# A change to a kernel

A Trainium2 kernel in raw Bass for eight cores. Each change is traced through the code before it is run; then its result is given, and at the end why.

## The inputs

From the reference program:

~~~python
D_MODEL = 1024
BATCH = 16
SEQ = 2048
DEPTH = 2
DEC_BATCH = 8
DEC_SEQ = 64
PAST_LEN = 4096
CHUNK = 64
W_A = D_MODEL
W_B = D_MODEL
W_C = D_MODEL
CONV_A = 3
CONV_B = 31
MLP_CHUNK = 128
C_GROUPS = 8
C_GROUP_DIM = W_C // C_GROUPS
N_BRANCH = 3
EPS = 1e-6
SPLITS = [W_A, W_A, W_A, W_A, 2 * W_B, W_B, W_C, W_C, W_C, D_MODEL, D_MODEL, D_MODEL]
PROJ_DIM = sum(SPLITS)
SPLIT_IDX = [int(i) for i in np.cumsum(SPLITS)[:-1]]
kernel_name = "parallel_conv_gmlp_stream_step"
def setup_inputs(seed: int = 0) -> dict:
    key = jax.random.key(seed)
    ks = jax.random.split(key, 20)
    nrm = lambda k, s: jax.random.normal(k, s, jnp.float32)
    return {
        "x_prompt": nrm(ks[0], (BATCH, SEQ, D_MODEL)),
        "x_sample": nrm(ks[1], (DEC_BATCH, DEC_SEQ, D_MODEL)),
        "cache_conv_a": nrm(ks[2], (DEPTH, DEC_BATCH, CONV_A - 1, W_A)),
        "cache_conv_b": nrm(ks[3], (DEPTH, DEC_BATCH, CONV_B - 1, W_B)),
        "norm_g": 1.0 + 0.05 * nrm(ks[4], (DEPTH, D_MODEL)),
        "w_in": nrm(ks[5], (DEPTH, D_MODEL, PROJ_DIM)) * D_MODEL ** -0.5,
        "conv_a_w": nrm(ks[6], (DEPTH, CONV_A, W_A)) * CONV_A ** -0.5,
        "conv_b_w": nrm(ks[7], (DEPTH, CONV_B, W_B)) * CONV_B ** -0.5,
        "conv_b_b": 0.02 * nrm(ks[8], (DEPTH, W_B)),
        "ln_b_g": 1.0 + 0.05 * nrm(ks[9], (DEPTH, W_B)),
        "ln_b_b": 0.02 * nrm(ks[10], (DEPTH, W_B)),
        "ln_c_g": 1.0 + 0.05 * nrm(ks[11], (DEPTH, W_C)),
        "ln_c_b": 0.02 * nrm(ks[12], (DEPTH, W_C)),
        "w_s": nrm(ks[13], (DEPTH, C_GROUPS, MLP_CHUNK, MLP_CHUNK)) * MLP_CHUNK ** -0.5,
        "b_s": 1.0 + 0.1 * nrm(ks[14], (DEPTH, C_GROUPS, MLP_CHUNK)),
        "gate_b": 0.02 * nrm(ks[15], (DEPTH, N_BRANCH, D_MODEL)),
        "w_branch": nrm(ks[16], (DEPTH, N_BRANCH, W_A, D_MODEL)) * W_A ** -0.5,
        "w_out": nrm(ks[17], (DEPTH, D_MODEL, D_MODEL)) * D_MODEL ** -0.5,
        "final_g": 1.0 + 0.05 * nrm(ks[18], (D_MODEL,)),
    }
~~~

## The kernel

This version passes the check below. Parts that the changes do not touch are left out, as marked.

~~~python
import numpy as np
from contextlib import ExitStack
import concourse.bass as bass
import concourse.mybir as mybir
from concourse.bass_utils import run_bass_kernel_spmd
F32 = mybir.dt.float32
BF16 = mybir.dt.bfloat16
AF = mybir.ActivationFunctionType
ALU = mybir.AluOpType
D = 1024
DEPTH = 2
EPS = 1e-6
KA = 3
KB = 31
HB = KB - 1
NSLOT = 4
NTMP = 10
# ... lines 18 to 25 stand in the diff
R_GB, R_LCG, R_CB = 8, 11, 12
NROW = 12 + KB
class Sched:
    ENG = ("pe", "act", "dve", "pool", "sp")
    def __init__(self):
        self.streams = {e: [] for e in self.ENG}
        self.count = {e: 0 for e in self.ENG}
        self.known = {e: {} for e in self.ENG}
# ... lines 34 to 37 left out
        self.fin = {}
        self.pipe = 0.0
# ... lines 40 to 56 left out
    def op(self, eng, fn, reads=(), writes=(), lane=None, cost=0.1, pipe=0.0):
        is_dma = lane is not None
        if eng in self.fill and not self.infill:
# ... lines 60 to 65 left out
        def add(tok):
            if tok is None:
                return
            key, val, src = tok
# ... lines 70 to 91 left out
        for key, val in deps.items():
# ... lines 93 to 103 left out
        for key, val in deps.items():
            if kn.get(key, 0) < val:
                kn[key] = val
                waits.append((key, val))
# ... lines 108 to 114 left out
        self.streams[eng].append((waits, fn, inc))
        return tok
    def barrier(self):
# ... lines 118 to 123 left out
        for e in self.ENG:
            waits = []
            kn = self.known[e]
            for key, val in allk.items():
                if key == e and e == "pe":
                    continue
                if kn.get(key, 0) < val:
                    kn[key] = val
                    waits.append((key, val))
            if waits:
                self.streams[e].append((waits, None, None))
# ... lines 135 to 141 left out
        assert i not in self.q
        self.q.append(i)
def tile_plan(n_seq, seq_len, samp_len):
    tiles = []
    col = 0
    for q in range(n_seq):
# ... lines 148 to 151 left out
        for i, n in enumerate(sizes):
            end = i == len(sizes) - 1
            segs = [(0, n, "p")]
# ... lines 155 to 161 left out
def build_program(n_seq, seq_len, samp_len=64):
# ... lines 163 to 165 left out
    def din(name, shape):
        return nc.dram_tensor(name, list(shape), F32, kind="ExternalInput").ap()
    def dout(name, shape):
        return nc.dram_tensor(name, list(shape), F32, kind="ExternalOutput").ap()
    xin = din("xin", (ntok * D,))
    wblk = din("wblk", (DEPTH, NBLK, 128, 4096))
# ... lines 172 to 179 left out
    nap = dout("nap", (DEPTH, n_seq, 128, 8 * (KA - 1)))
    nbp = dout("nbp", (DEPTH, n_seq, 128, 8 * HB))
    nas = dout("nas", (DEPTH, 128, 8 * (KA - 1)))
    nbs = dout("nbs", (DEPTH, 128, 8 * HB))
    nvs = dout("nvs", (DEPTH, samp_len, D))
    wall = nc.dram_tensor("wall", [DEPTH, NBLK, 128, 4096], BF16, kind="Internal").ap()
    x1 = nc.dram_tensor("x1", [ntok * D], F32, kind="Internal").ap()
    S = Sched()
    es = ExitStack()
    with es:
        def sb(name, shape, dt):
            return es.enter_context(nc.sbuf_tensor(name, list(shape), dt))
        hT = sb("hT", (128, 2, 8, 512), BF16)
        wring = sb("wring", (128, NSLOT, 4096), BF16)
        ya = sb("ya", (128, 8, 512), BF16)
        yb = sb("yb", (128, 8, 512), BF16)
        yc = sb("yc", (128, 8, 512), BF16)
        v_t = sb("v_t", (128, 4, D), BF16)
        mT = sb("mT", (128, 8, 512), BF16)
        co = sb("co", (128, 8, 512), F32)
        gluT = sb("gluT", (128, 8, HB + 512), BF16)
        xn = sb("xn", (128, 8, 512), F32)
        xr = sb("xr", (128, 4096), F32)
        pacc = sb("pacc", (128, 2, 512), F32)
        tmp_t = sb("tmp_t", (128, NTMP, 512), F32)
# ... lines 205 to 208 left out
        wsT = sb("wsT", (128, DEPTH, 8, 128), BF16)
        bias_sm = sb("bias_sm", (128, DEPTH, 8, 128), F32)
        par = sb("par_t", (128, DEPTH, 8, NROW), F32)
        hal_a = sb("hal_a", (128, 8, KA - 1), F32)
        hal_s = sb("hal_s", (128, 8, KA - 1), F32)
# ... lines 214 to 220 left out
        ps = es.enter_context(nc.psum_tensor("ps", [128, 4096], F32))
        gv = xr[:, :].rearrange("p (s n) -> p s n", s=4)
        xb = xr[:, :].rearrange("p (c n) -> p c n", c=8)
        banks = Free(8)
        tmps = Free(NTMP)
        def B(b, n, rows=128):
            return ps[0:rows, b * 512:b * 512 + n]
        def PB(b):
            return (("ps", b),)
        def TM(t):
            return (("tmp", t),)
# ... lines 232 to 238 left out
        def ACT(out, in_, func, reads, writes, **kw):
            c = 0.055 + 0.000833 * width(out)
            if "scale" in kw or "bias" in kw:
                c += 0.12
            if "accum_out" in kw:
                c += 0.2
            want = SETS.get(func)
            if func == AF.Tanh and tset[0] not in ("g", "s"):
                want = "g"
            if want is not None and want != tset[0]:
                c += 1.29
                tset[0] = want
            S.op("act", lambda e: e.activation(out=out, in_=in_, func=func, **kw), reads=reads, writes=writes, cost=c)
# ... lines 252 to 255 left out
        def TT(out, in0, in1, op, reads, writes, eng="dve"):
            S.op(eng, lambda e: e.tensor_tensor(out=out, in0=in0, in1=in1, op=op), reads=reads, writes=writes,
                 cost=ecost(eng, out, False))
        def STT(out, in0, scalar, in1, op0, op1, reads, writes):
            S.op("dve", lambda e: e.scalar_tensor_tensor(out=out, in0=in0, scalar=scalar, in1=in1, op0=op0, op1=op1),
                 reads=reads, writes=writes, cost=ecost("dve", out, not isinstance(scalar, float)))
        def TS(out, in0, s1, op0, reads, writes, s2=None, op1=None, eng="dve"):
            c = ecost(eng, out, not isinstance(s1, float))
            if op1 is None:
                S.op(eng, lambda e: e.tensor_scalar(out=out, in0=in0, scalar1=s1, scalar2=None, op0=op0),
                     reads=reads, writes=writes, cost=c)
            else:
                S.op(eng, lambda e: e.tensor_scalar(out=out, in0=in0, scalar1=s1, scalar2=s2, op0=op0, op1=op1),
                     reads=reads, writes=writes, cost=c)
        def COPY(out, in_, reads, writes, eng="dve"):
            S.op(eng, lambda e: e.tensor_copy(out=out, in_=in_), reads=reads, writes=writes, cost=0.15)
        def DMA(out, in_, reads, writes, lane, eng="sp", pipe=0.75):
            if eng != "sp":
                lane = eng + "_" + lane
            S.op(eng, lambda e: e.dma_start(out=out, in_=in_), reads=reads, writes=writes, lane=lane, cost=0.6, pipe=pipe)
# ... lines 276 to 281 left out
        def pcol(l, c, r):
            return par[:, l, c, r:r + 1]
# ... lines 284 to 287 left out
        def later(n, fn):
            dseq[0] += 1
            dues.append((now[0] + n, dseq[0], fn))
# ... lines 291 to 300 left out
        class Chain:
# ... lines 302 to 323 left out
            def finish(self):
                while not self.done:
                    if callable(self.cond) and not self.cond():
                        ok = False
                        for ch in list(chains):
                            if ch is not self and not ch.done and (not callable(ch.cond) or ch.cond()):
                                ch.step()
                                ok = True
                                break
                        assert ok, self.name
                        continue
                    self.step()
                if self in chains:
                    chains.remove(self)
# ... lines 338 to 352 left out
        def tick():
            now[0] += 1
            run_due()
            ring_pump()
            advance()
            fillers()
        def flush():
            while dues:
                now[0] += 1
                run_due()
# ... lines 363 to 366 left out
        W_PHASE = {"B1": 0, "V": 4, "M": 6, "UZ": 18, "O": 22, "A": 24, "B2": 32}
        def blk_id(key):
            return W_PHASE[key[0]] + key[1]
        raw = set()
        def emit_load(n):
            idx, l, key = plan[n]
            b = blk_id(key)
            s = n % NSLOT
# ... lines 375 to 383 stand in the diff
                if ("wall", plan[n][1], blk_id(plan[n][2])) not in S.last_w and n >= NSLOT:
                    if S.est((), (("w", n % NSLOT),)) > max(S.free["pool"], S.free["pe"]):
                        return
                emit_load(ring["next"])
                ring["next"] += 1
        def wload(idx, key):
            n = ring["use"]
            assert plan[n][0] == idx and plan[n][2] == key, (plan[n], idx, key)
            live.add(n)
            while ring["next"] <= n:
                assert ring["next"] - NSLOT not in live
                emit_load(ring["next"])
                ring["next"] += 1
            ring["use"] = n + 1
# ... lines 398 to 404 stand in the diff
            live.discard(slot_of[(idx, key)])
            ring_pump()
        def wtile(s, t, kk):
            return wring[:, s, (t * 8 + kk) * 128:(t * 8 + kk + 1) * 128]
        def proj(s, t, b, NT, rhs, reads):
            def f(e):
                ins = None
                for kk in range(8):
                    ins = e.matmul(B(b, NT), lhsT=wtile(s, t, kk), rhs=rhs(kk), start=(kk == 0), stop=(kk == 7))
# ... lines 414 to 419 left out
        def hproj(it, s, t, b, fine=False):
            h = H(it)
            NT = it["NT"]
            if fine:
                for kk in range(8):
                    def f(e, kk=kk):
                        return e.matmul(B(b, NT), lhsT=wtile(s, t, kk), rhs=hT[:, h, kk, 0:NT], start=(kk == 0),
                                        stop=(kk == 7))
                    PE(f, (("hT", h, kk), ("w", s)), PB(b), NT * 0.000422, more=(kk > 0))
                return
            proj(s, t, b, NT, lambda kk: hT[:, h, kk, 0:NT], hread(it))
        def xview(ap, it):
            c0, NT = it["col"], it["NT"]
# ... lines 433 to 446 left out
        def rms_stats(it, xt, xname, eng, ok=None):
# ... lines 448 to 467 left out
            for y in hi_lo(tmp_t[:, acc, 0:NT], TM(acc), NT, 0, eng):
                yield y
            tmps.put(acc)
            yield ("pe", (("hl", 0, 1),), ())
            yield lambda: len(banks.q) >= 3
            b = banks.get()
            bsum_mm(0, NT, b)
            lock[0] = False
            it["rb"] = b
# ... lines 477 to 502 stand in the diff
            for y in load_x(xb, "xr", xin if it["l"] == 0 else x1, None if it["l"] == 0 else "x1", it):
                yield y
        def final(it, eng):
            l, NT = it["l"], it["NT"]
            if l < DEPTH - 1:
                v = xview(x1, it)
                for c in range(8):
                    yield lambda c=c: it["o_n"] > c
                    yield ("sp", (("xr", c),), ())
# ... lines 512 to 528 left out
        def lnb(it):
            l, W = it["l"], it["cw"]
            e = "pool"
            prev = None
            for n in range(8):
# ... lines 534 to 538 left out
                if n == 0:
                    prev = (j, t)
                    continue
                yield (e, TM(t), ())
                if n == 1:
                    yield lambda: "vch" in it and it["vch"].done
                    yield (e, TM(t), ())
                    j0, t0 = prev
# ... lines 547 to 587 left out
        dq = []
        def gate(it, j):
            return j in it["co_ok"]
        def dve_chain(it, chs):
            l, W = it["l"], it["cw"]
            bk = [banks.get() for _ in chs]
            for ci, (j, ks) in enumerate(chs):
                k = ks[0]
                kw = dict(bias=pcol(l, j, R_CBB)) if k == 0 else {}
                ACT(B(bk[ci], W), glu_in(j, k, W), AF.Identity if k == 0 else AF.Copy, (("glu", j), "par"), PB(bk[ci]),
                    scale=pcol(l, j, R_CB + k), **kw)
# ... lines 599 to 649 left out
        def fill_dve():
            while dq:
                job = dq[0]
# ... lines 653 to 672 left out
        pq = []
        pp = [0]
        def pool_job(it, js):
            sh = {j: dict(lo=0, hi=KB - 1, two=False) for j in js}
            if 7 in js:
                it["sh"] = sh
            pq.append(dict(it=it, js=js, sh=sh, turn=0, adds=[]))
        def pool_over(job):
            return not job["adds"] and all(c["lo"] > c["hi"] for c in job["sh"].values())
# ... lines 682 to 688 left out
        def fill_act():
# ... lines 690 to 693 left out
            job = pq[0]
# ... lines 695 to 707 left out
            res = (("pacc", ci),) if k == 0 else (("prod", pp[0] % NPROD),)
# ... lines 709 to 718 left out
            ACT(out, glu_in(j, k, W), AF.Identity if k == 0 else AF.Copy, (("glu", j), "par"), res,
                scale=pcol(l, j, R_CB + k), **kw)
# ... lines 721 to 723 left out
        def fill_pool():
# ... lines 725 to 728 left out
            job = pq[0]
# ... lines 730 to 741 left out
            TT(out, acc, prod[:, p, 0:W], ALU.add, ares + (("prod", p),), ores, eng="pool")
            if full:
                it["fin"].append(j)
            return True
        S.fill["dve"] = fill_dve
        S.fill["act"] = fill_act
        S.fill["pool"] = fill_pool
        def conv_finish(it):
# ... lines 750 to 761 stand in the diff
        def halo_b(it, prev):
            l = it["l"]
            allg = tuple(("glu", j) for j in range(8))
            if it["first"]:
                S.op("pool", lambda e: e.memset(gluT[:, :, 0:HB], 0.0), writes=allg)
            else:
                n0 = prev["NT"]
                COPY(gluT[:, :, 0:HB], gluT[:, :, n0:n0 + HB], allg, allg, eng="pool")
            off = 0
            for (t0, n, kind) in it["segs"]:
                if kind == "s":
                    TS(gluT[:, :, off:off + HB], chal_f[:, l], 2.0, ALU.mult, ("chal",) + allg, allg, eng="pool")
                off += HB + n
        def seg_offs(it, h):
            out = []
            off = 0
            for (t0, n, kind) in it["segs"]:
# ... lines 779 to 812 stand in the diff
                            STT(gfin[:, gi, j, :], tmp_t[:, t, e0:e0 + HB], 1.0,
                                ps[:, b1 * 512 + e0:b1 * 512 + e0 + HB], ALU.add, ALU.mult, TM(t) + PB(b1),
# ... lines 815 to 832 stand in the diff
                        if gi == 0 or len(it["segs"]) > 1:
                            g = gfin[:, gi].rearrange("p a b -> p (a b)")
# ... lines 835 to 840 stand in the diff
            for (t0, n, kind) in it["segs"]:
                for c0 in range(t0, t0 + n, 128):
                    chunks.append((c0, min(128, t0 + n - c0), kind))
            it["chunks"] = chunks
            sV = [wload(idx, ("V", 0)), wload(idx, ("V", 1))]
            S0, S1, E2, MM, RR, NM = 0, 4, 8, 12, 16, 20
            SR = tuple(("st", q) for q in range(6))
            for s, (c0, rows, kind) in enumerate(chunks):
                for hf in range(2):
# ... lines 850 to 884 left out
            def stats():
                for s, (c0, rows, kind) in enumerate(chunks):
                    g = (("xr", 2 * s), ("xr", 2 * s + 1))
                    yield ("act", g, ())
                    ACT(v_t[0:rows, s, :], gv[0:rows, s, :], AF.Square, g, (("v", s), ("st", 2)),
                        scale=1.0 / 32.0, accum_out=st[0:rows, E2 + s:E2 + s + 1])
# ... lines 891 to 924 left out
        def ph_Mac(it, pr, half, keep):
            idx, NT = it["n"], it["NT"]
            j = 2 * pr + half
            s = wload(idx, ("M", 3 * pr + half))
            t0 = m_gate(it, s, 0, j, 0)
            yield
            t2 = m_gate(it, s, 1, j, 2)
            yield
            m_branch(it, s, 2, 0, t0, lambda: None)
            yield
            def add():
                TT(keep[j][0], tmp_t[:, t0, 0:NT], tmp_t[:, t2, 0:NT], ALU.add, TM(t0) + TM(t2), keep[j][1], eng="pool")
                tmps.put(t2)
                if keep[j][2] is None:
                    tmps.put(t0)
            if keep[j] is None:
                keep[j] = (tmp_t[:, t0, 0:NT], TM(t0), t0)
            m_branch(it, s, 3, 2, t2, add)
            wdone(idx, ("M", 3 * pr + half))
            yield
        def ph_Mb(it, pr, keep, eng):
            idx, NT = it["n"], it["NT"]
            s = wload(idx, ("M", 3 * pr + 2))
            for half in range(2):
                j = 2 * pr + half
# ... lines 950 to 955 stand in the diff
                    if t0 is not None:
                        tmps.put(t0)
                m_branch(it, s, 2 * half + 1, 1, t1, add)
                if half == 1:
                    wdone(idx, ("M", 3 * pr + 2))
                yield
        def ph_M(it):
            keep = [None] * 8
            for pr in range(4):
                for half in range(2):
                    for y in ph_Mac(it, pr, half, keep):
                        yield
                for y in ph_Mb(it, pr, keep, "pool"):
                    yield
        def ph_O(it, half):
            idx, NT = it["n"], it["NT"]
# ... lines 972 to 1012 left out
        def ph_UZ(it, q, pend):
            idx, NT = it["n"], it["NT"]
            s = wload(idx, ("UZ", q))
            for jj in range(2):
# ... lines 1017 to 1029 left out
                def ev1(bz=bz, tt=tt):
                    STT(B(bz, NT), tmp_t[:, tt, 0:NT], 1.0, B(bz, NT), ALU.add, ALU.mult, PB(bz) + TM(tt), PB(bz))
                    tmps.put(tt)
                def ev2(bz=bz, tu=tu):
                    TT(tmp_t[:, tu, 0:NT], B(bz, NT), tmp_t[:, tu, 0:NT], ALU.mult, PB(bz) + TM(tu), TM(tu))
                    banks.put(bz)
                later(1, ev1)
                later(2, ev2)
                if pend:
# ... lines 1039 to 1051 stand in the diff
                t1 = tmps.get()
                ACT(tmp_t[:, t1, 0:NT], B(bc, NT), AF.Copy, PB(bc), TM(t1))
                banks.put(bc)
                for (t0, n, kind, off) in offs:
                    dst = tT[:, r3, off:off + KA - 1]
                    if kind == "s":
                        COPY(dst, chal_a[:, l, j, :], ("chal",), TR, eng="pool")
                    elif it["first"]:
                        S.op("pool", lambda e, dst=dst: e.memset(dst, 0.0), writes=TR)
# ... lines 1061 to 1063 left out
                bx = banks.get()
# ... lines 1065 to 1075 left out
                def e_k(k, bx=bx, r3=r3, TR=TR, j=j):
                    if k == 0:
                        ACT(B(bx, AW), tT[:, r3, 0:AW], AF.Copy, TR + ("par",), PB(bx), scale=pcol(l, j, R_CA))
                    else:
                        STT(B(bx, AW), tT[:, r3, k:k + AW], pcol(l, j, R_CA + k), B(bx, AW), ALU.mult, ALU.add,
                            TR + ("par",) + PB(bx), PB(bx))
                later(1, e_t)
                later(2, lambda e_k=e_k: e_k(0))
                later(3, lambda e_k=e_k: e_k(1))
                later(4, lambda e_k=e_k: e_k(2))
                yield
                bb = banks.get()
                hproj(it, s, 2, bb)
# ... lines 1089 to 1095 stand in the diff
                def e_3(bb=bb, t2=t2):
                    TT(tmp_t[:, t2, 0:NT], B(bb, NT), tmp_t[:, t2, 0:NT], ALU.mult, PB(bb) + TM(t2), TM(t2))
# ... lines 1098 to 1118 stand in the diff
            offs = seg_offs(it, HB)
            for j in range(8):
                if j % 4 == 0:
                    s = wload(idx, ("B2", j // 4))
                bz = banks.get()
                hproj(it, s, j % 4, bz)
                if j % 4 == 3:
                    wdone(idx, ("B2", j // 4))
                t2 = tmps.get()
                ACT(tmp_t[:, t2, 0:NT], B(bz, NT), AF.Silu, PB(bz), TM(t2))
                banks.put(bz)
                def e_y(j=j, t2=t2):
                    for (t0, n, kind, off) in offs:
                        TT(yb[:, j, t0:t0 + n], co[:, j, off:off + n], tmp_t[:, t2, t0:t0 + n], ALU.mult,
                           TM(t2) + (("co", j),), (("yb", j),))
                    tmps.put(t2)
                    if nxt is not None:
# ... lines 1136 to 1148 stand in the diff
            DMA(lb, lcb_in[l].partition_broadcast(128), (), rl, "pl", pipe=1.5)
            yield ("sp", (), rb)
            DMA(bb, bs_in[l].partition_broadcast(128), (), rb, "pb", pipe=1.5)
            yield ("pool", rw, ())
# ... lines 1153 to 1161 stand in the diff
                def f(e, b=b, hf=hf):
                    ins = None
                    for gg in range(4):
                        g = hf * 4 + gg
                        ins = e.matmul(ps[:, b * 512 + gg * 128:b * 512 + (gg + 1) * 128],
                                       lhsT=lb[:, g * 128:(g + 1) * 128], rhs=wl[:, g * 128:(g + 1) * 128],
                                       start=True, stop=True)
                    return ins
                PE(f, rw + rl, PB(b), 0.94)
# ... lines 1171 to 1199 stand in the diff
        store_no = {}
        for n, (idx, l, key) in enumerate(plan):
            use_no.append(sum(1 for p in plan[:n] if p[1] == l and p[2] == key))
# ... lines 1203 to 1209 stand in the diff
        S.op("pool", lambda e: e.memset(st[:], 0.0), writes=tuple(("st", q) for q in range(6)))
        DMA(par[:, :, :, :].rearrange("p l c r -> p (l c r)"), par_in, (), ("par",), "pp", eng="act")
        DMA(chal_a[:, :, :, :].rearrange("p l c r -> p (l c r)"), ca_in, (), ("chal",), "pc", eng="act")
        DMA(chal_f[:, :, :, :].rearrange("p l c r -> p (l c r)"), cb_in, (), ("chal",), "pc", eng="act")
        g0 = norm(items[0], "dve", lambda: True, lambda: True)
        for _ in range(9):
            next(g0)
        ring_pump()
        hv = par[:, :, :, R_HALF:NROW].rearrange("p l c r -> p (l c) r")
        TS(hv, hv, 0.5, ALU.mult, ("par",), ("par",))
        for _ in g0:
            pass
        c0 = []
        def drive(gen):
            for _ in gen:
                tick()
        def conv_l1():
# ... lines 1227 to 1232 stand in the diff
                if ("wall", 1, b) in S.last_w:
                    continue
# ... lines 1235 to 1242 stand in the diff
            pv = items[n - 1] if n else None
            it["pv"] = pv
            nx = items[n + 1] if n + 1 < len(items) else None
            if n == 3:
# ... lines 1247 to 1279 stand in the diff
            drive(ph_UZ(it, 0, pend))
            cf = []
            if pv is not None:
                cr[0].finish()
                cf.append(Chain(final(pv, "pool"), "final%d" % pv["n"]))
                drive(ph_O(pv, 0))
                drive(ph_O(pv, 1))
            for q in range(1, 4):
# ... lines 1288 to 1298 stand in the diff
            if cn is not None:
                cn.finish()
        it = items[-1]
        cr = Chain(resid(it, lambda: True), "res")
        NT = it["NT"]
        keep = [(xn[:, j, 0:NT], (("xn", j),), None) for j in range(8)]
        for j in range(8):
            drive(ph_Mac(it, j // 2, j % 2, keep))
# ... lines 1307 to 1309 left out
        for pr in range(4):
# ... lines 1311 to 1325 left out
        def emit(eng_handle, name):
            for waits, fn, inc in S.streams[name]:
                for key, val in waits:
                    eng_handle.wait_ge(sems[key], val)
# ... lines 1330 to 1334 left out
        def _(e):
            emit(e, "pe")
        @block.scalar
        def _(e):
            emit(e, "act")
        @block.vector
        def _(e):
            emit(e, "dve")
        @block.gpsimd
        def _(e):
            emit(e, "pool")
        @block.sync
        def _(e):
            emit(e, "sp")
    return nc
N_CORES = 8
# ... lines 1351 to 1379 left out
def make_in_maps(inputs, n_cores, n_seq):
# ... lines 1381 to 1389 left out
    par = np.concatenate([
# ... lines 1391 to 1393 left out
    shared = dict(
        wblk=weight_blocks(f(inputs["w_in"]), f(inputs["w_branch"]), f(inputs["w_out"])),
        par=f(par.reshape(128, -1)),
# ... lines 1397 to 1409 left out
def kernel(**inputs):
    xp = np.asarray(inputs["x_prompt"])
    batch, seq, _ = xp.shape
# ... lines 1413 to 1416 left out
    res = run_bass_kernel_spmd(nc, maps, core_ids=list(range(N_CORES)))
    R = res.results
# ... lines 1419 to 1431 left out
    nap = np.concatenate([rows_of(r["nap"], KA - 1) for r in R], axis=1)
    nbp = np.concatenate([rows_of(r["nbp"], HB) for r in R], axis=1)
    nas = np.stack([rows_of(r["nas"], KA - 1) for r in R], axis=1)
# ... lines 1435 to 1437 left out
    return tuple(np.ascontiguousarray(o, dtype=np.float32) for o in outs)
~~~

## The check

Each version is built for the chip and then run in the instruction-level simulator with its race detector on. The run must end, and the outputs must be finite and agree with the reference within bounds. A version can fail by a data race, a semaphore race, a deadlock, NaN or inf, wrong values, a read of memory that it has not written, or a refusal by the build. The simulator fills memory that was never written with NaN and refuses most reads of bytes that still belong to an earlier tile. The race detector takes semaphore waits and drains, with what follows from them, as order. Queue order serves between TensorE's matmuls and transposes, except in the row-tile case below; on another engine it does not order a compute instruction's write after an earlier compute instruction's read, whatever the distance. It also counts as data races, when nothing orders them, two engines on one PSUM bank and 32-partition quadrant, reads included; two matmuls from different row tiles of one tiling mode into one bank and quadrant; and two Pool instructions in which different Q7 cores both read or both write the same 16 partitions, the cores being counted from each operand's start partition. A wait on an engine's compute instruction covers its earlier compute instructions. Most reads of SBUF or PSUM bytes last written under another tensor's name are refused, padding included.

## Change 1, to the kernel above

~~~diff
--- before.py
+++ after.py
@@ -18,8 +18,10 @@
 NPROD = 4
 NBLK = 34
 TPREP = 1
-PATF = (2, 1, 0)
-PATL = (2, 1, 0)
+B2AT = 6
+VAT = 2
+PATF = (0,)
+PATL = (2, 1, 3)
 CROOM = -1.0
 R_CBB, R_LBG, R_LBB, R_CA, R_NG, R_FG = 0, 1, 2, 3, 6, 7
 R_HALF = 8
@@ -375,9 +377,9 @@
             if ("wall", l, b) not in S.last_w:
                 raw.add(n)
                 gate = (("xn", 7 if n else 1),) if n < NSLOT else ()
-                DMA(wring[:, s, :], wblk[l, b], gate, (("w", s),), "w%d" % s, eng="pool", pipe=6.6)
+                DMA(wring[:, s, :], wblk[l, b], gate, (("w", s),), "w%d" % s, eng="pool", pipe=7.2)
             else:
-                DMA(wring[:, s, :], wall[l, b], (("wall", l, b), ("wh", l, b)), (("w", s),), "w%d" % s, pipe=2.95)
+                DMA(wring[:, s, :], wall[l, b], (("wall", l, b), ("wh", l, b)), (("w", s),), "w%d" % s, pipe=3.03)
         def ring_pump():
             while ring["next"] < len(plan) and ring["next"] < ring["use"] + NSLOT and ring["next"] - NSLOT not in live:
                 n = ring["next"]
@@ -398,7 +400,7 @@
             l, b = plan[n][1], blk_id(key)
             if n in raw and ("wall", l, b) not in S.last_w and use_no[n] >= store_no[b]:
                 DMA(wall[l, b], wring[:, n % NSLOT, :], (("w", n % NSLOT),), (("wall", l, b),), "ws%d" % (n % NSLOT),
-                    pipe=2.95)
+                    pipe=3.03)
             slot_of[(idx, key)] = n
             return n % NSLOT
         def wdone(idx, key):
@@ -477,26 +479,29 @@
             yield ("act", PB(b), ())
             ACT(B(b, NT), B(b, NT), AF.Ln, PB(b) + ("epsc",), PB(b), bias=epsc[:, 0:1])
             ACT(B(b, NT), B(b, NT), AF.Exp, PB(b), PB(b), scale=-0.5)
-        def load_x(dst, dname, src, res, it):
+        def load_x(dst, dname, src, res, it, ok=None):
             v = xview(src, it)
             NT = it["NT"]
             for c in range(8):
                 rd = () if res is None else ((res, it["t"], c),)
+                if ok is not None:
+                    yield lambda c=c: ok(c)
                 yield ("sp", rd, ((dname, c),))
                 DMA(dst[:, c, 0:NT], v[:, c, :], rd, ((dname, c),), "%sl%d" % (dname, c))
-        def norm(it, eng, ok, okm):
+        def norm(it, eng, ok, okm, okl=None, src=None):
             l, NT, h = it["l"], it["NT"], H(it)
-            for y in load_x(xn, "xn", xin if l == 0 else x1, None if l == 0 else "x1", it):
+            xt, xname = src or (xn, "xn")
+            for y in load_x(xt, xname, xin if l == 0 else x1, None if l == 0 else "x1", it, okl):
                 yield y
             yield okm
-            for y in rms_stats(it, xn, "xn", eng):
+            for y in rms_stats(it, xt, xname, eng):
                 yield y
             b = it["rb"]
             yield ok
             for c in range(8):
-                yield ("dve", (("xn", c),) + PB(b), (("hT", h, c),))
-                STT(hT[:, h, c, 0:NT], xn[:, c, 0:NT], pcol(l, c, R_NG), B(b, NT), ALU.mult, ALU.mult,
-                    (("xn", c), "par") + PB(b), (("hT", h, c),))
+                yield ("dve", ((xname, c),) + PB(b), (("hT", h, c),))
+                STT(hT[:, h, c, 0:NT], xt[:, c, 0:NT], pcol(l, c, R_NG), B(b, NT), ALU.mult, ALU.mult,
+                    ((xname, c), "par") + PB(b), (("hT", h, c),))
             banks.put(b)
         def resid(it, ok):
             yield ok
@@ -750,12 +755,14 @@
             n = 0
             S.infill = True
             forced[0] = True
-            while dq or pq:
+            def left():
+                return any(job["it"] is it for job in dq) or any(job["it"] is it and not pool_over(job) for job in pq)
+            while left():
                 if dq and S.free["dve"] <= S.free["pool"] + 0.5 and fill_dve():
                     continue
                 if fill_pool() or fill_act() or fill_dve():
                     continue
-                assert not (dq or pq), (dq, pq, len(banks.q))
+                assert not left(), len(banks.q)
             S.infill = False
             forced[0] = False
             return n
@@ -779,34 +786,41 @@
                 out.append((t0, n, kind, off))
                 off += h + n
             return out
-        def ph_B1(it, prev):
-            l, idx, NT = it["l"], it["n"], it["NT"]
-            halo_b(it, prev)
+        def b1_init(it, prev):
             it["cw"] = conv_w(it)
             it["fin"] = []
             it["m_done"] = False
-            if prev is None:
-                it["co_ok"] = set(range(8))
-            else:
-                it["co_ok"] = set()
-            s = None
-            for j in range(8):
-                if j % 2 == 0:
-                    s = wload(idx, ("B1", j // 2))
+            it["co_ok"] = set(range(8)) if prev is None else set()
+        def b1_jobs(it, j):
+            if j == 1:
+                dq.append(dict(it=it, chs=[(0, list(range(KB))), (1, list(range(KB)))]))
+            elif j == 3:
+                pool_job(it, (2, 3))
+            elif j == 5:
+                dq.append(dict(it=it, chs=[(4, list(range(KB))), (5, list(range(KB)))]))
+            elif j == 7:
+                pool_job(it, (6, 7))
+                dq.append(dict(it=it, chs=None))
+                it["lnb"] = Chain(lnb(it), "lnb%d" % it["n"])
+        def b1_block(it, q, s, done, aside=False):
+            NT = it["NT"]
+            for j in (2 * q, 2 * q + 1):
                 b1 = banks.get()
-                hproj(it, s, (j % 2) * 2, b1, fine=(idx == 0 and j == 0))
+                hproj(it, s, (j % 2) * 2, b1, fine=(it["n"] == 0 and j == 0))
                 yield
                 b2 = banks.get()
                 hproj(it, s, (j % 2) * 2 + 1, b2)
-                if j % 2 == 1:
-                    wdone(idx, ("B1", j // 2))
+                if j % 2 == 1 and done is not None:
+                    wdone(*done)
                 t = tmps.get()
                 ACT(tmp_t[:, t, 0:NT], B(b2, NT), AF.Tanh, PB(b2), TM(t), scale=0.5)
                 banks.put(b2)
                 def ev(j=j, b1=b1, t=t):
                     for (t0, n, kind, off) in seg_offs(it, HB):
-                        STT(gluT[:, j, off + HB:off + HB + n], tmp_t[:, t, t0:t0 + n], 1.0,
-                            ps[:, b1 * 512 + t0:b1 * 512 + t0 + n], ALU.add, ALU.mult, TM(t) + PB(b1), (("glu", j),))
+                        dst = yb[:, j, t0:t0 + n] if aside else gluT[:, j, off + HB:off + HB + n]
+                        STT(dst, tmp_t[:, t, t0:t0 + n], 1.0,
+                            ps[:, b1 * 512 + t0:b1 * 512 + t0 + n], ALU.add, ALU.mult, TM(t) + PB(b1),
+                            (("yb" if aside else "glu", j),))
                         if it["end"]:
                             gi = 0 if kind == "p" else 1
                             e0 = t0 + n - HB
@@ -815,18 +829,32 @@
                                 (("gfin", gi),))
                     tmps.put(t)
                     banks.put(b1)
-                    if j == 1:
-                        dq.append(dict(it=it, chs=[(0, list(range(KB))), (1, list(range(KB)))]))
-                    elif j == 3:
-                        pool_job(it, (2, 3))
-                    elif j == 5:
-                        dq.append(dict(it=it, chs=[(4, list(range(KB))), (5, list(range(KB)))]))
-                    elif j == 7:
-                        pool_job(it, (6, 7))
-                        dq.append(dict(it=it, chs=None))
-                        it["lnb"] = Chain(lnb(it), "lnb%d" % idx)
+                    if not aside:
+                        b1_jobs(it, j)
                 later(1, ev)
                 yield
+        def b1_swap(it, prev):
+            yield lambda: not any(job["it"] is prev for job in dq) and \
+                all(job["it"] is not prev or pool_over(job) for job in pq)
+            halo_b(it, prev)
+            NT = it["NT"]
+            for j in range(8):
+                yield ("sp", (("yb", j),), (("glu", j),))
+                DMA(gluT[:, j, HB:HB + NT], yb[:, j, 0:NT], (("yb", j),), (("glu", j),), "sw%d" % j, pipe=0.5)
+                b1_jobs(it, j)
+        def ya_swap(it):
+            NT = it["NT"]
+            for j in range(8):
+                yield ("sp", (("m", j),), (("ya", j),))
+                DMA(ya[:, j, 0:NT], mT[:, j, 0:NT], (("m", j),), (("ya", j),), "sy%d" % j, pipe=0.5)
+        def ph_B1(it, prev):
+            l, idx = it["l"], it["n"]
+            halo_b(it, prev)
+            b1_init(it, prev)
+            for q in range(4):
+                s = wload(idx, ("B1", q))
+                for y in b1_block(it, q, s, (idx, ("B1", q))):
+                    yield
             if it["end"]:
                 def fin():
                     for gi, dst in ((0, nbp[l, it["q"]]), (1, nbs[l])):
@@ -835,6 +863,17 @@
                             TS(g, g, 0.5, ALU.mult, (("gfin", gi),), (("gfin", gi),))
                             DMA(dst, g, (("gfin", gi),), (("nb", l, it["q"], gi),), "ob%d" % gi)
                 later(3, fin)
+        def ph_B1two(it, it2):
+            halo_b(it, None)
+            b1_init(it, None)
+            b1_init(it2, it)
+            idx = it["n"]
+            sl = {}
+            for who, q in ((0, 0), (0, 1), (1, 0), (1, 1), (0, 2), (1, 2), (0, 3), (1, 3)):
+                if who == 0:
+                    sl[q] = wload(idx, ("B1", q))
+                for y in b1_block((it, it2)[who], q, sl[q], (idx, ("B1", q)) if who else None, aside=bool(who)):
+                    yield
         def ph_V(it):
             l, idx, NT, h = it["l"], it["n"], it["NT"], H(it)
             chunks = []
@@ -950,6 +989,7 @@
                 t1 = m_gate(it, s, 2 * half, j, 1)
                 yield
                 def add(j=j, t1=t1):
+                    it["mb_n"] = j + 1
                     ap, res, t0 = keep[j]
                     TT(mT[:, j, 0:NT], ap, tmp_t[:, t1, 0:NT], ALU.add, res + TM(t1), (("m", j),), eng=eng)
                     tmps.put(t1)
@@ -1039,13 +1079,28 @@
                     sm(it, *pend.pop(0))
                 pend.append((j, tu))
                 yield
-        def ph_A(it):
-            l, idx, NT = it["l"], it["n"], it["NT"]
-            offs = seg_offs(it, KA - 1)
-            AW = NT + (KA - 1) * (len(offs) - 1)
+        def ph_A(*its):
+            idx = its[0]["n"]
             for j in range(8):
                 s = wload(idx, ("A", j))
-                r3 = j % 2
+                for i, it in enumerate(its):
+                    for y in a_tile(it, j, s, (len(its) * j + i) % 2, (idx, ("A", j)) if it is its[-1] else None, i > 0):
+                        yield
+            it = its[-1]
+            l = it["l"]
+            if it["end"]:
+                def fin():
+                    DMA(nap[l, it["q"]], hal_a[:, :, :].rearrange("p a b -> p (a b)"), tuple(("hal_a", j) for j in range(8)),
+                        (("na", l, it["q"], 0),), "oa0")
+                    if len(it["segs"]) > 1:
+                        DMA(nas[l], hal_s[:, :, :].rearrange("p a b -> p (a b)"), tuple(("hal_s", j) for j in range(8)),
+                            (("na", l, 0, 1),), "oa1")
+                later(3, fin)
+        def a_tile(it, j, s, r3, done, aside):
+                l, NT = it["l"], it["NT"]
+                offs = seg_offs(it, KA - 1)
+                AW = NT + (KA - 1) * (len(offs) - 1)
+                yt, yname = (mT, "m") if aside else (ya, "ya")
                 TR = (("tT", r3),)
                 bc = banks.get()
                 hproj(it, s, 0, bc)
@@ -1089,7 +1144,8 @@
                 yield
                 bz = banks.get()
                 hproj(it, s, 3, bz)
-                wdone(idx, ("A", j))
+                if done is not None:
+                    wdone(*done)
                 t2 = tmps.get()
                 ACT(tmp_t[:, t2, 0:NT], B(bz, NT), AF.Silu, PB(bz), TM(t2))
                 banks.put(bz)
@@ -1098,21 +1154,13 @@
                     banks.put(bb)
                 def e_y(bx=bx, t2=t2, j=j):
                     for (t0, n, kind, off) in offs:
-                        TT(ya[:, j, t0:t0 + n], ps[:, bx * 512 + off:bx * 512 + off + n], tmp_t[:, t2, t0:t0 + n],
-                           ALU.mult, PB(bx) + TM(t2), (("ya", j),))
+                        TT(yt[:, j, t0:t0 + n], ps[:, bx * 512 + off:bx * 512 + off + n], tmp_t[:, t2, t0:t0 + n],
+                           ALU.mult, PB(bx) + TM(t2), ((yname, j),))
                     banks.put(bx)
                     tmps.put(t2)
                 later(1, e_3)
                 later(3, e_y)
                 yield
-            if it["end"]:
-                def fin():
-                    DMA(nap[l, it["q"]], hal_a[:, :, :].rearrange("p a b -> p (a b)"), tuple(("hal_a", j) for j in range(8)),
-                        (("na", l, it["q"], 0),), "oa0")
-                    if len(it["segs"]) > 1:
-                        DMA(nas[l], hal_s[:, :, :].rearrange("p a b -> p (a b)"), tuple(("hal_s", j) for j in range(8)),
-                            (("na", l, 0, 1),), "oa1")
-                later(3, fin)
         def ph_B2(it, nxt):
             idx, NT = it["n"], it["NT"]
             s = None
@@ -1136,13 +1184,15 @@
                         nxt["co_ok"].add(j)
                 later(1, e_y)
                 yield
+        prep_go = [False]
         def prep_ws(l):
-            wl = yb[:, 0:4, :].rearrange("p c n -> p (c n)").bitcast(F32)
-            lb = yb[:, 4:8, :].rearrange("p c n -> p (c n)").bitcast(F32)
-            bb = mT[:, 0:4, :].rearrange("p c n -> p (c n)").bitcast(F32)
-            rw = tuple(("yb", j) for j in range(4))
-            rl = tuple(("yb", j) for j in range(4, 8))
-            rb = tuple(("m", j) for j in range(4))
+            (w1, n1), (w2, n2) = ((ya, "ya"), (yc, "yc")) if l == 0 else ((yb, "yb"), (mT, "m"))
+            wl = w1[:, 0:4, :].rearrange("p c n -> p (c n)").bitcast(F32)
+            lb = w1[:, 4:8, :].rearrange("p c n -> p (c n)").bitcast(F32)
+            bb = w2[:, 0:4, :].rearrange("p c n -> p (c n)").bitcast(F32)
+            rw = tuple((n1, j) for j in range(4))
+            rl = tuple((n1, j) for j in range(4, 8))
+            rb = tuple((n2, j) for j in range(4))
             yield ("sp", (), rw)
             DMA(wl, ws_in[l], (), rw, "pw", pipe=1.5)
             yield ("sp", (), rl)
@@ -1153,9 +1203,10 @@
             wv = wl.rearrange("p (g q) -> p g q", g=8)
             S.op("pool", lambda e: e.affine_select(out=wv, in_=wv, pattern=[[0, 8], [1, 128]], compare_op=ALU.is_ge,
                                                    fill=0.0, base=0, channel_multiplier=-1), reads=rw, writes=rw, cost=1.1)
-            yield ("dve", rw, ())
-            COPY(wsT[:, l].rearrange("p g q -> p (g q)"), wl, rw, (("wsT", l),))
+            yield ("act", rw, ())
+            ACT(wsT[:, l].rearrange("p g q -> p (g q)"), wl, AF.Copy, rw, (("wsT", l),))
             for hf in range(2):
+                yield lambda: prep_go[0]
                 yield ("pe", rw + rl, ())
                 yield lambda: len(banks.q) >= 3
                 b = banks.get()
@@ -1171,29 +1222,43 @@
                 yield ("dve", PB(b), ())
                 o = bias_sm[:, l, hf * 4:hf * 4 + 4, :].rearrange("p g q -> p (g q)")
                 TT(o, B(b, 512), bb[:, hf * 512:(hf + 1) * 512], ALU.add, PB(b) + rb, (("bsm", l),))
-                TS(o, o, 0.5, ALU.mult, (("bsm", l),), (("bsm", l),))
+                ACT(o, o, AF.Copy, (("bsm", l),), (("bsm", l),), scale=0.5)
                 banks.put(b)
         items = []
         for l in range(DEPTH):
             for t, T in enumerate(tiles):
                 it = dict(T)
-                it.update(l=l, t=t, n=len(items), m_done=False, m_on=False, o_n=0)
+                it.update(l=l, t=t, n=len(items), m_done=False, m_on=False, o_n=0, mb_n=0)
                 items.append(it)
         def addp(i, *keys):
             for k in keys:
                 plan.append((i["n"], i["l"], k))
         for n, it in enumerate(items):
             pv = items[n - 1] if n else None
-            first = [[("B1", q) for q in range(4)], [("V", 0), ("V", 1)]]
-            for ks in (first[::-1] if n == 1 else first):
-                addp(it, *ks)
-            if pv is not None:
-                addp(pv, ("B2", 0), ("B2", 1), *[("M", q) for q in range(12)])
             pa = [("A", j) for j in range(8)]
+            first = [("B1", q) for q in range(4)]
+            vv = [("V", 0), ("V", 1)]
+            if n in (1, 2):
+                mm = [("M", q) for q in range(12) if q % 3 < 2]
+                b2 = [("B2", 0), ("B2", 1)]
+                if n == 1:
+                    addp(it, *vv)
+                    addp(pv, *mm[:B2AT], *b2, *mm[B2AT:])
+                else:
+                    addp(pv, *mm[:VAT])
+                    addp(it, *vv)
+                    addp(pv, *mm[VAT:])
+                    addp(it, *first)
+                    addp(pv, *b2)
+                addp(pv, *[("M", q) for q in range(2, 12, 3)])
+            else:
+                addp(it, *(vv + first if n == 3 else first + vv))
+                if pv is not None:
+                    addp(pv, ("B2", 0), ("B2", 1), *[("M", q) for q in range(12)])
             addp(it, *(pa if n == 0 else []), ("UZ", 0))
             if pv is not None:
                 addp(pv, ("O", 0), ("O", 1))
-            addp(it, ("UZ", 1), ("UZ", 2), ("UZ", 3), *(pa if n else []))
+            addp(it, ("UZ", 1), ("UZ", 2), ("UZ", 3), *(pa if n > 1 else []))
         addp(items[-1], *[("M", q) for q in range(12) if q % 3 < 2], ("B2", 0), ("B2", 1),
              *[("M", q) for q in range(2, 12, 3)], ("O", 0), ("O", 1))
         use_no = []
@@ -1203,7 +1268,7 @@
             if idx == 0:
                 late_kind = key[0] in ("B2", "M", "O")
                 q = sum(1 for p in plan[:n] if p[0] == 0 and (p[2][0] in ("B2", "M", "O")) == late_kind)
-                store_no[blk_id(key)] = (PATL if late_kind else PATF)[q % 3]
+                store_no[blk_id(key)] = (PATL if late_kind else PATF)[q % (len(PATL) if late_kind else len(PATF))]
         S.op("pool", lambda e: e.memset(ones[:], 1.0 / 1024.0), writes=("ones",))
         S.op("pool", lambda e: e.memset(epsc[:], EPS), writes=("epsc",))
         S.op("pool", lambda e: e.memset(mhalf[:], -0.5), writes=("mhalf",))
@@ -1227,6 +1292,7 @@
             used = [("B1", 4), ("V", 2), ("UZ", 4), ("A", 8), ("B2", 2), ("M", 12), ("O", 2)]
             order = [W_PHASE[k] + q for k, m in used for q in range(m)]
             t = now[0]
+            cvn = 0
             yield lambda: all(("wall", 0, b) in S.last_w for b in range(NBLK))
             for b in order[1::2] + order[::2]:
                 yield lambda: now[0] > t and S.pipe <= S.free["pe"] + CROOM
@@ -1235,8 +1301,9 @@
                 for hf in range(2):
                     t = now[0]
                     hs = slice(hf * 2048, hf * 2048 + 2048)
-                    DMA(wall[1, b][:, hs], wblk[1, b][:, hs], (), (("wall" if hf else "wh", 1, b),), "cv%d" % (b % 4),
-                        eng="pool", pipe=3.3)
+                    DMA(wall[1, b][:, hs], wblk[1, b][:, hs], (), (("wall" if hf else "wh", 1, b),), "cv%d" % (cvn % 8),
+                        eng="pool", pipe=3.6)
+                    cvn += 1
                     if not hf:
                         yield lambda: now[0] > t and S.pipe <= S.free["pe"] + CROOM
         for n, it in enumerate(items):
@@ -1247,33 +1314,70 @@
                 Chain(conv_l1(), "cv")
             cn = None
             if nx is not None:
-                cn = Chain(norm(nx, "pool", (lambda pv=pv: pv is None or pv["m_done"]),
-                                (lambda pv=pv: pv is None or pv["m_on"])), "norm%d" % nx["n"])
-            if n == 1:
+                mac1 = n in (1, 2)
+                cn = Chain(norm(nx, "pool" if n else "dve", (lambda pv=pv: pv is None or pv["m_done"]),
+                                (lambda pv=pv: pv is None or pv["m_on"]),
+                                (lambda c, pv=pv: pv["mb_n"] > c) if mac1 else None,
+                                (xb, "xr") if n == 0 else None), "norm%d" % nx["n"])
+            cr = []
+            def vres(pv=pv, cr=cr, it=it):
+                cr.append(Chain(resid(pv, lambda: it["vch"].done), "res%d" % pv["n"]))
+            if n == 0:
+                later(TPREP, lambda: c0.append(Chain(prep_ws(0), "ws0")))
+                drive(ph_B1two(it, nx))
+                sw = Chain(b1_swap(nx, it), "swap")
+                drive(ph_V(it))
+                cp = c0[0]
+            elif n <= 2:
+                if n == 1:
+                    drive(ph_V(it))
+                    later(1, vres)
+                keep = [(xn[:, j, 0:pv["NT"]], (("xn", j),), None) for j in range(8)]
+                for j in range(8):
+                    if n == 1 and j == B2AT:
+                        conv_finish(pv)
+                        sw.finish()
+                        pv["lnb"].finish()
+                        drive(ph_B2(pv, it))
+                    if n == 2 and j == VAT:
+                        drive(ph_V(it))
+                        later(1, vres)
+                    drive(ph_Mac(pv, j // 2, j % 2, keep))
+                if n == 1:
+                    flush()
+                    yas = Chain(ya_swap(it), "ya")
+                else:
+                    conv_finish(pv)
+                    drive(ph_B1(it, pv))
+            elif n == 3:
                 drive(ph_V(it))
                 conv_finish(pv)
                 drive(ph_B1(it, pv))
             else:
-                if n == 0:
-                    later(TPREP, lambda: c0.append(Chain(prep_ws(0), "ws0")))
                 drive(ph_B1(it, pv))
                 drive(ph_V(it))
-                if n == 0:
-                    cp = c0[0]
             if pv is not None:
-                cr = []
-                later(1, lambda pv=pv, cr=cr, it=it: cr.append(
-                    Chain(resid(pv, lambda: it["vch"].done), "res%d" % pv["n"])))
+                if n > 2:
+                    later(1, vres)
                 pv["lnb"].finish()
+                if n == 3:
+                    cp.finish()
                 if n == 1:
-                    cp.finish()
-                drive(ph_B2(pv, it))
+                    yas.finish()
+                if n > 1:
+                    drive(ph_B2(pv, it))
                 pv["m_on"] = True
-                drive(ph_M(pv))
+                if n > 2:
+                    drive(ph_M(pv))
+                else:
+                    for pr in range(4):
+                        drive(ph_Mb(pv, pr, keep, "pool"))
                 pv["m_done"] = True
             pend = []
             if n == 0:
-                drive(ph_A(it))
+                for k, _ in enumerate(ph_A(it, nx)):
+                    prep_go[0] = prep_go[0] or k >= 6
+                    tick()
                 flush()
                 cp.finish()
             it["vch"].finish()
@@ -1288,11 +1392,11 @@
                 drive(ph_UZ(it, q, pend))
             while pend:
                 sm(it, *pend.pop(0))
-            if n == 0:
+            if n == 2:
                 cp = Chain(prep_ws(1), "ws1")
-            if n:
+            if n > 1:
                 drive(ph_A(it))
-            if nx is not None and n > 0:
+            if nx is not None and n > 2:
                 conv_finish(it)
             for c in cf:
                 c.finish()
~~~

### Trace

1. Hunks in order.
 - Constants: adds `B2AT = 6`, `VAT = 2`; alters `PATF` and `PATL`.
 - Loads and stores: only `pipe=` cost numbers change.
 - `load_x`/`norm`: a per-column gate `okl`, and a source that may be `xb` ("xr").
 - `conv_finish`: drains one item's jobs only.
 - `ph_B1` is split into `b1_init`, `b1_jobs`, `b1_block`. New are `b1_swap` (DMA yb to gluT), `ya_swap` (DMA mT to ya) and `ph_B1two`.
 - `ph_Mb`: sets `mb_n`.
 - `ph_A(*its)`/`a_tile`: two items per weight block, the second writing mT.
 - `prep_ws`: layer 0 staging moves to ya and yc, two ops move to ACT, and the PE part is gated by `prep_go`.
 - Plan: new order for items 1, 2 and 3.
 - `store_no`: modulus by list length.
 - `conv_l1`: eight "cv" lanes.
 - Main loop: new order for n = 0, 1, 2, 3, and `prep_ws(1)` starts at n == 2.

2. Plan against use. At n=0 the plan is B1 0..3, V, A 0..7, UZ 0..3. `ph_B1two` loads q in order 0, 1, 2, 3; with q=0 and 1 both live, two of four slots are held. At n=1 the plan is V, M 0,1,3,4,6,7, B2, M 9,10, then M 2,5,8,11. The loop breaks for B2 at j=6, and `3 * pr + half` for j=6,7 is 9,10. At n=2, M 0,1 come first, then V at j=2, the rest, B1, B2. n=3 now has V, B1, B2, M. `pa` is planned for n=0 and n>1, as driven. The `wload` assertion holds.

3. The yb stand-in for item 1. `b1_block(..., aside=True)` writes `yb[:, j, t0:t0 + n]`, and `b1_swap` later copies it to `gluT[:, j, HB:HB + NT]`. Could B2 of item 0 overwrite yb first? At n=1, j=6 the order is `conv_finish(pv)`, `sw.finish()`, `pv["lnb"].finish()`, `drive(ph_B2(pv, it))`. All eight swap DMAs are issued before B2 writes yb, and each names ("yb", j) as a read. Could the swap disturb item 0's convolution? Its first yield waits until no dq job of `prev` is left and every pool job is over, and `halo_b` runs before the copies. This closes.

4. The mT stand-in. Item 1's ya goes to ("m", j). Item 0's `ph_Mac` reads ya(0) for all eight j, then `flush()`, then `ya_swap`, and `yas.finish()` precedes the `ph_Mb` that writes mT. Both orders hold. In `ph_A`, r3 is (2j+i)%2 = i, so the items use separate tT slots; item 1 at j comes after item 0 at the same j.

5. The keep buffers in xn. At n=1 and 2, `keep[j]` is `xn[:, j]`, and `norm(nx)` refills xn under `pv["mb_n"] > c`. `add` sets `mb_n` and issues the reading TT in one call with no yield between, so the refill is always issued after the read and is tracked by ("xn", c).

6. hT of item 1. `ph_B1two` first reads item 1's hT half in entry (1, 0), after two blocks of four yields. Is the norm chain fully emitted by then? No `cn.finish()` stands before it; the printed one is at the end of the iteration. Emission depends on ticks through `advance()`, whose pacing is left out, as is `hread`. If the chain were behind, hT would be read unwritten and give NaN. The printed lines do not settle this; it stays a possible fault.

7. `prep_ws(0)`. `wl = w1[:, 0:4, :]` with w1 = ya, as fp32: 4 × 512 × 2 = 4096 bytes, 1024 floats. So ya column j=0 covers 256 floats, groups 0 and 1 of w_s. `lb` is ya 4..7, `bb` is yc 0..3. The matmul reads `lhsT=lb[...]`, `rhs=wl[...]`, and is emitted only after `yield lambda: prep_go[0]`. The flag is set in one place: `prep_go[0] = prep_go[0] or k >= 6`, inside the loop over `ph_A(it, nx)`. Does item 0's `ya` write come earlier?

8. Counting. Item 0's j=0 tile has three printed yields (after x, after b, after z) and perhaps a fourth in the omitted lines 1061-1063. `later(3, e_y)` is called just before the last one. With four yields, three ticks have passed (k=0,1,2), so e_y is due at tick 6, the tick of k=5. With three yields it is due at the tick of k=4. The flag rises at k=6. Even with five yields the due falls in the tick of k=6, where `run_due()` precedes `advance()`.

9. So `TT(yt[:, j, t0:t0 + n], ...)` with yt = ya and j=0 is emitted before the prep matmul on every count. The scheduler orders in emission order: the TT waits for earlier readers of ("ya", 0), and the matmul then waits for the TT. There is no race and no unwritten byte, but the matmul takes item 0's branch-A output, pairs of bf16 read as fp32, for groups 0 and 1. Nothing forces the matmul earlier: `cp.finish()` comes after `ph_A`, and a false `cond` is not stepped by `finish`.

10. Size. `lb` is one row broadcast to all partitions, so the term is `ln_c_b[d]` times a column sum over 128 partitions. The right sum is of order 1 or less, since w_s has scale 128^-0.5. The replaced data is a product of order 0.6, giving a sum near 7. With `ln_c_b` about 0.02, the bias in groups 0 and 1 of layer 0 is off by about 0.13 on a value near 1. It is stored in `bias_sm` and used for every layer-0 tile. Diluted through the branch sum and the residual, that is of the order of two percent of an output, with larger single elements. The values are finite; how tight the bounds are is not stated. The `wsT` copy sits before the gate and may be emitted in time.

11. Remaining places. `prep_ws(1)` uses yb and mT from the end of n=2, after the last reads by Mb and O; `cp.finish()` at n == 3 precedes B2 and M, so layer 1 keeps its data. `ACT(o, o, AF.Copy, ..., scale=0.5)` is fp32 SBUF to SBUF, legal. The SBUF-to-SBUF swap DMAs are plain bf16 copies from SP; the Trainium skill's DMA page ties a plain or transposing copy to SP/ACT and casts to GpSimd. "cv" DMAs cast and stay on pool. `store_no` of 3 is reached, since layer 0 has at least eight items.

12. Weighing. The overwrite of ya column 0 before the layer-0 bias matmul follows from the printed counts on every schedule, giving finite wrong values; its size leaves some chance that the bounds let it through. The late norm of item 1 is only possible and would show as NaN. The forecast is wrong values.

Verdict before the run: it gives wrong values (chance of passing: 36 in 100).

### Result

The version read memory that it had not written, or went out of bounds.

~~~text
RuntimeError: Attempt to read data for sbuf tensor hT (id: 6) accessed memory that's uninitialized
~~~

## Trying a fix

Step 6 found it: the uninitialized `hT` is item 1's half, read in `ph_B1two` before `norm(nx)` is wholly emitted. A repair must finish `cn` before that read. Steps 7 to 9's slip, `ya` overwritten before prep reads it, is mended too: prep finishes before `ph_A`.

~~~diff
--- before.py
+++ after.py
@@ -864,5 +864,5 @@
                             DMA(dst, g, (("gfin", gi),), (("nb", l, it["q"], gi),), "ob%d" % gi)
                 later(3, fin)
-        def ph_B1two(it, it2):
+        def ph_B1two(it, it2, cn):
             halo_b(it, None)
             b1_init(it, None)
@@ -873,4 +873,6 @@
                 if who == 0:
                     sl[q] = wload(idx, ("B1", q))
+                else:
+                    cn.finish()
                 for y in b1_block((it, it2)[who], q, sl[q], (idx, ("B1", q)) if who else None, aside=bool(who)):
                     yield
@@ -1325,5 +1327,5 @@
             if n == 0:
                 later(TPREP, lambda: c0.append(Chain(prep_ws(0), "ws0")))
-                drive(ph_B1two(it, nx))
+                drive(ph_B1two(it, nx, cn))
                 sw = Chain(b1_swap(nx, it), "swap")
                 drive(ph_V(it))
@@ -1376,9 +1378,9 @@
             pend = []
             if n == 0:
-                for k, _ in enumerate(ph_A(it, nx)):
-                    prep_go[0] = prep_go[0] or k >= 6
-                    tick()
                 flush()
+                prep_go[0] = True
                 cp.finish()
+                drive(ph_A(it, nx))
+                flush()
             it["vch"].finish()
             drive(ph_UZ(it, 0, pend))
~~~

All eight writes of item 1's `hT` half are now emitted before its first projection, so the tracked dependency orders them. The layer-0 bias matmuls likewise precede both writers of `ya` and `mT`. The new risk is an assertion in `finish` if banks or a left-out lock block every chain; few banks are held at either point. A further fault in the swaps or the reordered phases may have been hidden, which keeps the chance moderate. Chance of passing: 70 in 100.

The patched version passed the check.

The pass confirms that item 1's norm was the missing writer; the patched version was not run on a chip. The `cn.finish()` hunk cures the fault and keeps the paired B1 blocks, giving up some freedom to spread the norm over later ticks. The second hunk also gives up overlapping the layer-0 bias matmuls with phase A. The pass of both hunks together proves neither its need nor the harm of the `ya` overwrite.

## Why change 1 failed

`S.op` stores an instruction's waits when it is called (`self.streams[eng].append((waits, fn, inc))`), so they can name only what is already emitted; a later write is ordered behind the read. Before the change, `cn.finish()` ended each iteration ahead of the next item's projections.

A chip would be harmed: engines synchronise only through semaphores, as the Trainium skill's architecture page says, so the matmul would take stale bytes.

The trace in hindsight. Step 6 reached the place, asked the right question, and left it as "a possible fault". It observed "No `cn.finish()` stands before it" and then let the unprinted pacing excuse the case. Steps 6 and 12 also expected the fault to show as NaN, but the simulator refused the read as uninitialized. Correctness needed something between `Chain(norm(nx, ...))` and entry (1, 0) that forces the writes of item 1's `hT` half to be emitted, and the printed code has nothing of the kind. Eight ticks stood against sixteen load and STT steps plus the statistics, so the chain could not be assumed complete.

Step 12 then ranked the `ya` overwrite of steps 7 to 10 first, although its effect depended on an unstated bound. The failing run stopped at `hT`, and the patched version changes both places at once. These two runs do not show whether the overwrite alone would have exceeded the bounds. Even if it would, it comes later than the first item-1 projection, so the read of `hT` is met first.

To carry over. When a change makes one phase consume a second item whose producer is a background chain, look for the line or gate that makes the chain emit the writes that are read before the first consumer is emitted; with a scheduler that orders by emission, its absence means that a read may go out without a wait.
